# A change to a kernel

A Trainium2 kernel in Tile. Each change is traced through the code before it is run; then its result is given, and at the end why.

## The inputs

From the reference program:

~~~python
D_MODEL = 1024
BATCH = 1
SEQ = 256
DEPTH = 2
GRID_W = 64
CTX_LEN = 256
N_MIXERS = 3
N_CONV_LAYERS = (DEPTH + 2) // N_MIXERS
N_RET_LAYERS = (DEPTH + 1) // N_MIXERS
N_ATT_LAYERS = DEPTH // N_MIXERS
CONV_WIDTH = 31
RET_HEADS = 4
RET_QK_DIM = D_MODEL // RET_HEADS
RET_V_DIM = 2 * D_MODEL // RET_HEADS
RET_CHUNK = 128
ATT_Q_HEADS = 16
ATT_KV_HEADS = 4
ATT_HEAD_DIM = 64
ATT_WINDOW = 128
ATT_BLOCK = 128
FFN_HIDDEN = -(-8 * D_MODEL // (3 * 256)) * 256
ROPE_BASE = 10000.0
NORM_EPS = 1e-6
NEG_INF = -1e30
kernel_name = 'hybrid_conv_retention_swa_dit'
_drawn_inputs = setup_inputs
def setup_inputs(seed: int = 0) -> dict:
    key = jax.random.key(seed)
    ks = iter(jax.random.split(key, 32))
    nrm = lambda shape, scale: jax.random.normal(next(ks), shape, jnp.float32) * scale
    D = D_MODEL
    ret_proj = 2 * RET_HEADS * RET_QK_DIM + 2 * RET_HEADS * RET_V_DIM
    att_proj = (ATT_Q_HEADS + 2 * ATT_KV_HEADS) * ATT_HEAD_DIM
    gam = 1.0 - np.exp(np.linspace(np.log(1.0 / 32), np.log(1.0 / 512), RET_HEADS))
    dec_logit = jnp.asarray(np.log(gam / (1.0 - gam)), jnp.float32)
    return {
        'x': nrm((BATCH, SEQ, D), 1.0),
        'c': nrm((BATCH, D), 1.0),
        'ctx': nrm((BATCH, CTX_LEN, D), 1.0),
        'c_ctx': nrm((D,), 1.0),
        'ada_w': nrm((DEPTH, D, 6 * D), 0.5 * D ** -0.5),
        'ada_b': nrm((DEPTH, 6 * D), 0.01),
        'norm_mix': 1.0 + nrm((DEPTH, D), 0.02),
        'norm_ffn': 1.0 + nrm((DEPTH, D), 0.02),
        'conv_w1': nrm((N_CONV_LAYERS, D, 2 * D), D ** -0.5),
        'conv_b1': nrm((N_CONV_LAYERS, 2 * D), 0.01),
        'conv_dw': nrm((N_CONV_LAYERS, CONV_WIDTH, D), CONV_WIDTH ** -0.5),
        'conv_dw_b': nrm((N_CONV_LAYERS, D), 0.01),
        'conv_norm': 1.0 + nrm((N_CONV_LAYERS, D), 0.02),
        'conv_w2': nrm((N_CONV_LAYERS, D, D), D ** -0.5),
        'ret_w_in': nrm((N_RET_LAYERS, D, ret_proj), D ** -0.5),
        'ret_decay_f': dec_logit[None] + nrm((N_RET_LAYERS, RET_HEADS), 0.1),
        'ret_decay_b': dec_logit[None] + nrm((N_RET_LAYERS, RET_HEADS), 0.1),
        'ret_w_out': nrm((N_RET_LAYERS, RET_HEADS * RET_V_DIM, D), (RET_HEADS * RET_V_DIM) ** -0.5),
        'att_w_qkv': nrm((N_ATT_LAYERS, D, att_proj), D ** -0.5),
        'att_q_norm': 1.0 + nrm((N_ATT_LAYERS, ATT_HEAD_DIM), 0.02),
        'att_k_norm': 1.0 + nrm((N_ATT_LAYERS, ATT_HEAD_DIM), 0.02),
        'att_sink': nrm((N_ATT_LAYERS, ATT_Q_HEADS), 0.5),
        'att_w_o': nrm((N_ATT_LAYERS, ATT_Q_HEADS * ATT_HEAD_DIM, D), (ATT_Q_HEADS * ATT_HEAD_DIM) ** -0.5),
        'ffn_w_gu': nrm((DEPTH, D, 2 * FFN_HIDDEN), D ** -0.5),
        'ffn_w_down': nrm((DEPTH, FFN_HIDDEN, D), FFN_HIDDEN ** -0.5),
    }
def setup_inputs(seed=0):
    import zlib
    import numpy as np
    out = dict(_drawn_inputs(seed))
    spreads = {}
    factors = {'ada_b': 3.517,
     'norm_mix': 6.812,
     'norm_ffn': 6.538,
     'conv_b1': 8.0,
     'conv_dw_b': 8.0,
     'conv_norm': 8.0}
    for name, (base, spread) in spreads.items():
        noise = np.random.default_rng([zlib.crc32(name.encode()), seed]).standard_normal(out[name].shape)
        drawn = base * np.exp(spread * noise) if base else spread * noise
        out[name] = jnp.asarray(drawn.astype(out[name].dtype))
    for name, factor in factors.items():
        out[name] = (out[name] * factor).astype(out[name].dtype)
    return out
~~~

## The kernel

This version passes the check below. Parts that the changes do not touch are left out, as marked.

~~~python
from contextlib import ExitStack
import numpy as np
import concourse.bass as bass
from concourse import mybir
from concourse._compat import with_exitstack
F32 = mybir.dt.float32
F32R = mybir.dt.float32r
I32 = mybir.dt.int32
AF = mybir.ActivationFunctionType
ALU = mybir.AluOpType
PSUM = bass.MemoryType.PSUM
P = 128
D = 1024
KC = D // P
TOK = 256
TAPS = 31
PAD = TAPS // 2
HID = 2816
HC = HID // P
HEADS = 4
DK = 256
DV = 512
EPS = 1e-6
CST_W = 292
_SM = {}
_o = 0
for _n, _w in (("cT", 256), ("ab", 96), ("ng", 32), ("b1", 16), ("dw", KC * TAPS), ("dwb", 8),
               ("cn", 8), ("dec", 8)):
    _SM[_n] = (_o, _o + _w)
    _o += _w
SMALL_W = _o
ADA_PAIRS = [(f, 8 + f) for f in range(8)]
ADA_PAIRS += [(16 + 2 * i, 17 + 2 * i) for i in range(4)]
ADA_PAIRS += [(24 + f, 32 + f) for f in range(8)]
ADA_ROWS = (2, 4, 6, 8, 9, 17, 18, 19)
ADA_PE = [i for i in range(20) if i not in ADA_ROWS]
ROWS_AT = [(0, 2), (1, 1), (1, 1), (1, 1), (1, 1), (1, 1), (1, 1), (1, 1)]
K_PAIRS = 2
GROUPS = [0, 3, 3, 3, 3, 3, 6, 5]
POOL = [7, 7, 7, 7, 7, 7, 5, 4]
MAXG = 6
LATE = (5, 6, 7)
GLU_DVE = (7,)
TURN = [9, 1, 1, 2, 3, 9, 1, 5]
LO_AT = [18, 18, 20, 22]
W1_AHEAD = 3
CUT = 7
LO_DVE = (2, 3, 4, 5, 6, 7)
MEAN_AT = 4
Z4 = 2
WSPLIT = 4
K4 = 5
YW = TOK + 2 * PAD
W2_AT = 3
ADA_Z4 = (15, 16)
Z4_STEP = 9
PACC = 2
W2_FILL = 7
GATE_AT = 2
ADA_AUX = (10, 14, 17)
ADA_K4 = (11, 13, 14)
T2 = 5
CROW_AT = (5, 6)
GU_POOL = (0, 1)
W2_ENG = (1, 1)
CTX_AT = ((1, 3), (1, 4), (1, 6), (1, 7))
HD1 = 3
QK_POOL = (0, 1)
CTX1_AT = ((1, 2), (1, 3))
PIN_SPLIT = 1
V_POOL = 1
FFN_AT = (3, 3, 4, 2, 2)
OUT_W = 256
T3_W2 = (3, 4, 6, 7)
T3_DN = (2, 3, 4, 5)
@with_exitstack
def trunk_kernel(ctx: ExitStack, tc, x_in, ctx_in, cond, small, consts, rope, dist, ada, adas, adat,
                 w1a, w1b, dwd, w2, gu0, dn0, dn0l, wqk, wv, wg, wo, gu1, dn1, out):
    nc = tc.nc
    cp = ctx.enter_context(tc.tile_pool(name="cp", bufs=1))
    wp = ctx.enter_context(tc.tile_pool(name="wp", bufs=3))
    pA = ctx.enter_context(tc.tile_pool(name="pA", bufs=1))
    sp = ctx.enter_context(tc.tile_pool(name="sp", bufs=2))
    ps = ctx.enter_context(tc.tile_pool(name="ps", bufs=1, space=PSUM))
    pss = ExitStack()
    psa = pss.enter_context(tc.tile_pool(name="psa", bufs=1, space=PSUM))
    acc_pool = [psa, 4]
    cvs = ExitStack()
    cv = cvs.enter_context(tc.tile_pool(name="cv", bufs=1))
    def acc(name):
        return acc_pool[0].tile([P, 512], F32, tag="acc", name=name, bufs=acc_pool[1])
    def aux(name):
        return ps.tile([P, 512], F32, tag="aux", name=name, bufs=2)
    one = cp.tile([P, 1], F32, name="one")
    nc.gpsimd.memset(one, 1.0)
    tabl = cp.tile([P, 1], F32, name="tabl")
    nc.scalar.activation(tabl, one, AF.Silu)
    junk0 = cv.tile([P, 4, 2 * YW], F32, tag="z4", name="junk0", bufs=Z4).rearrange("p q t -> p (q t)")
    nc.scalar.dma_start(junk0[0:1, 0:2 * D], cond)
    sm = cp.tile([P, SMALL_W], F32, name="sm")
    nc.scalar.dma_start(sm, small)
    cst = cp.tile([P, CST_W], F32, name="cst")
    nc.scalar.dma_start(cst, consts)
    ident = cst[:, 0:128]
    sel = cst[:, 128:130]
    neg_mean0 = cst[:, 130:258]
    mean32 = cst[:, 258:290]
    sel2 = cst[:, 290:292]
    def smc(n):
        a, b = _SM[n]
        return sm[:, a:b]
    res = cp.tile([P, 4, D], F32, name="res")
    def load_tokens(src, t0):
        for t in range(2):
            nc.sync.dma_start(res[:, t0 + t, :], src[t * P:(t + 1) * P, :])
    crow0 = cv.tile([P, 4, 2 * YW], F32, tag="z4", name="crow0", bufs=Z4)
    crow0 = crow0.rearrange("p q t -> p (q t)")[:, 0:2 * D]
    for q in range(4):
        pc = aux("crow")
        for j in range(4):
            tc.keep_in_program_order(nc.tensor.matmul(pc[32 * j:32 * j + 32, :], one[0:1, :].to_broadcast([1, 32]),
                                 junk0[0:1, 512 * q:512 * q + 512], start=True, stop=True))
        nc.scalar.activation(crow0[:, 512 * q:512 * q + 512], pc, AF.Silu)
    load_tokens(x_in, 0)
    mods = [cp.tile([P, 48, 2], F32, name=f"mods{l}") for l in range(2)]
    modA = [[cp.tile([P, KC, 2], F32, name=f"modA{l}{j}") for j in range(2)] for l in range(2)]
    ab = smc("ab").rearrange("p (l c) -> p l c", l=2)
    ng = smc("ng").rearrange("p (l c) -> p l c", l=4)
    csil = cp.tile([P, KC, 32], F32, name="csil")
    nc.scalar.activation(csil.rearrange("p k c -> p (k c)"), smc("cT"), AF.Silu)
    pin = tc.keep_in_program_order
    def load(src, n=2048, name="w", also=lambda i: None):
        raw = wp.tile([P, 2048], F32, tag="raw", name="raw_" + name)
        also(nc.sync.dma_start(raw[:, :n], src))
        return raw
    def split_hi(raw, n, name, also=lambda i: None):
        out_ = []
        for c in range(0, n, 1024):
            m = min(1024, n - c)
            hi = wp.tile([P, 1024], F32R, tag="wh", name="wh_" + name, bufs=WSPLIT)
            lo = wp.tile([P, 1024], F32R, tag="wl", name="wl_" + name, bufs=WSPLIT)
            also(nc.scalar.activation(hi[:, :m], raw[:, c:c + m], AF.Copy))
            out_.append((hi, lo))
        return out_
    def split_lo(raw, n, parts, eng=None, also=lambda i: None):
        for i, (hi, lo) in enumerate(parts):
            c = 1024 * i
            m = min(1024, n - c)
            also((eng or nc.vector).tensor_tensor(lo[:, :m], raw[:, c:c + m], hi[:, :m].bitcast(F32), op=ALU.subtract))
    def weights(src, n=2048, name="w", also=lambda i: None, eng=None):
        raw = load(src, n, name)
        parts = split_hi(raw, n, name, also)
        split_lo(raw, n, parts, eng, also)
        return parts
    def weights_into(hi, lo, src, name, also=lambda i: None):
        raw = load(src, 2048, name)
        parts = [(hi[:, c:c + 1024], lo[:, c:c + 1024]) for c in (0, 1024)]
        for i, (a, b) in enumerate(parts):
            also(nc.scalar.activation(a, raw[:, 1024 * i:1024 * i + 1024], AF.Copy))
        split_lo(raw, 2048, parts, nc.gpsimd, also)
        return parts
    def kview(ws, width):
        per_ = 1024 // width
        def at(k, c=slice(0, None)):
            w = ws[k // per_]
            o = (k % per_) * width
            stop = width if c.stop is None else c.stop
            return w[0][:, o + c.start:o + stop], w[1][:, o + c.start:o + stop]
        return at
    def mm3(o, a, b, first, last, also=lambda i: None):
        also(nc.tensor.matmul(o, a[0], b[0], start=first, stop=False))
        also(nc.tensor.matmul(o, a[0], b[1], start=False, stop=False))
        also(nc.tensor.matmul(o, a[1], b[0], start=False, stop=last))
    def rsqrt(a, y, shape, also=lambda i: None):
        i1 = sp.tile(shape, I32, tag="rs_i", name="rs_i")
        nh = sp.tile(shape, F32, tag="rs_h", name="rs_h")
        tt = sp.tile(shape, F32, tag="rs_t", name="rs_t")
        also(nc.vector.tensor_scalar(i1, a.bitcast(I32), 1, None, op0=ALU.arith_shift_right))
        also(nc.vector.tensor_scalar(y.bitcast(I32), i1, -1.0, 1597463007.0, op0=ALU.mult, op1=ALU.add))
        also(nc.vector.tensor_scalar(nh, a, -0.5, None, op0=ALU.mult))
        for _ in range(3):
            also(nc.vector.tensor_tensor(tt, y, y, op=ALU.mult))
            also(nc.vector.tensor_tensor(tt, tt, nh, op=ALU.mult))
            also(nc.vector.scalar_tensor_tensor(y, tt, 1.5, y, op0=ALU.add, op1=ALU.mult))
    late_raw = []
    def ada_load(i, also=lambda i: None):
        if i in ADA_K4:
            raw = [sp.tile([P, 1024], F32, tag="k4", name=f"raw_ada{i}", bufs=K4) for _ in range(2)]
            for hf in range(2):
                also(nc.sync.dma_start(raw[hf], ada[ADA_PE.index(i), :, 1024 * hf:1024 * hf + 1024]))
        else:
            if late_raw:
                r = late_raw[0].tile([P, 2048], F32, tag="rawt", name=f"raw_ada{i}", bufs=2)
                also(nc.sync.dma_start(r, ada[ADA_PE.index(i)]))
            else:
                r = load(ada[ADA_PE.index(i)], name=f"ada{i}", also=also)
            raw = [r[:, 0:1024], r[:, 1024:2048]]
        return [r.rearrange("p (k c) -> p k c", c=256) for r in raw]
    def ada_sums(i, raw=None, get=aux, also=lambda i: None):
        raw = ada_load(i) if raw is None else raw
        pa = get(f"ada{i}")
        for k in range(KC):
            j = k % 4
            also(nc.tensor.matmul(pa[32 * j:32 * j + 32, 0:256], csil[:, k, :], raw[k // 4][:, j, :],
                                  start=(k < 4), stop=(k >= 4)))
        return pa
    def ada_rows(i, pa, also=lambda i: None):
        sb = sp.tile([P, 256], F32, tag="adasb", name="adasb", bufs=3)
        also(nc.scalar.activation(sb, pa[:, 0:256], AF.Copy))
        return sb
    def ada_cols(i, pa, sb, also=lambda i: None):
        for h in range(2):
            also(nc.tensor.matmul(pa[:, 256 + 2 * h:258 + 2 * h], sb[:, 128 * h:128 * h + 128], sel,
                                  start=True, stop=True))
    def ada_mods(i, pa, also=lambda i: None):
        for h in range(2):
            c = ADA_PAIRS[i][h]
            also(nc.scalar.activation(mods[0][:, c, :], pa[:, 256 + 2 * h:258 + 2 * h], AF.Identity,
                                      bias=ab[:, 0, c:c + 1]))
    def ada_block(i, raw=None):
        pa = ada_sums(i, raw)
        ada_cols(i, pa, ada_rows(i, pa))
        ada_mods(i, pa)
    def mod_scale(l, j, f0=0, f1=KC):
        c = 8 if j == 0 else 32
        g = ng[:, 2 * l + j, f0:f1].unsqueeze(2).to_broadcast([P, f1 - f0, 2])
        return nc.vector.scalar_tensor_tensor(modA[l][j][:, f0:f1, :], mods[l][:, c + f0:c + f1, :], 1.0, g,
                                              op0=ALU.add, op1=ALU.mult)
    def mod_AB(l, j, f, s):
        c = (0 if j == 0 else 24) + f
        return modA[l][j][:, f, s:s + 1], mods[l][:, c, s:s + 1]
    dr = ctx.enter_context(tc.tile_pool(name="dr", bufs=1, space=bass.MemoryType.DRAM))
    gate_rows = {}
    def gate_to_rows(l, j, also=lambda i: None):
        c = 16 if j == 0 else 40
        pt = aux(f"gr{l}{j}")
        cs = sp.tile([P, 2, KC], F32, tag="gcs", name="gcs")
        also(nc.scalar.activation(cs, mods[l][:, c:c + KC, :].rearrange("p c s -> p s c"), AF.Copy))
        also(nc.tensor.transpose(pt[0:16, 0:P], cs.rearrange("p s c -> p (s c)"), ident))
        sb = sp.tile([16, P], F32, tag="grow", name="grow")
        also(nc.scalar.activation(sb, pt[0:16, 0:P], AF.Copy))
        d = dr.tile([2, D], F32, name=f"grd{l}{j}")
        nc.sync.dma_start(d.rearrange("s (c p) -> (s c) p", p=P), sb)
        gate_rows[l, j] = d
    def gate_bc(l, j, s):
        g = sp.tile([P, D], F32, tag="k4", name=f"gate{l}{j}{s}", bufs=K4)
        nc.sync.dma_start(g, gate_rows[l, j][s:s + 1, :].to_broadcast([P, D]))
        return g
    def normed(tiles, xt=None, also=lambda i: None):
        n = len(tiles)
        outs = [xt[:, i, :] if xt is not None else sp.tile([P, D], F32, tag="k4", name="xn", bufs=K4)
                for i in range(n)]
        ss = sp.tile([P, n], F32, tag="ss", name="ss")
        for i, t in enumerate(tiles):
            also(nc.scalar.activation(outs[i], res[:, t, :], AF.Square, accum_out=ss[:, i:i + 1]))
        a = sp.tile([P, n], F32, tag="rs_a", name="rs_a")
        rstd = sp.tile([P, n], F32, tag="rstd", name="rstd")
# ... lines 258 to 262 left out
    def new_act(pool, name):
        return (pool.tile([P, KC, 512], F32R, tag="ah", name="ah_" + name),
                pool.tile([P, KC, 512], F32R, tag="al", name="al_" + name))
    def t2(name):
        return sp.tile([P, 512], F32, tag="t2", name=name, bufs=T2)
    def split_to(hi, lo, t, also=lambda i: None):
        also(nc.vector.tensor_copy(hi, t))
        also(nc.vector.tensor_tensor(lo, t, hi.bitcast(F32), op=ALU.subtract))
    def norm(l, j, s, tiles, h, c0):
        norm_T(l, j, s, normed(tiles), h, c0)
    def norm_T(l, j, s, xs, h, c0, also=lambda i: None):
        for _ in norm_parts(l, j, s, xs, h, c0, also):
            pass
    def norm_parts(l, j, s, xs, h, c0, also=lambda i: None, also_split=lambda i: None):
        w = P * len(xs)
        fb = 512 // w
        for f0 in range(0, KC, fb):
# ... lines 280 to 284 left out
            for fi in range(fb):
                A, B = mod_AB(l, j, f0 + fi, s)
# ... lines 287 to 289 left out
    def residual(t, n, pacc, gate, also=lambda i: None, c=None, w=512):
        c = 512 * n if c is None else c
        tmp = t2("rtmp")[:, 0:w]
        sl, o = slice(c, c + w), c - 512 * n
        also(nc.vector.tensor_tensor(tmp, pacc[:, o:o + w], gate[:, sl], op=ALU.mult))
        also(nc.vector.tensor_tensor(res[:, t, sl], res[:, t, sl], tmp, op=ALU.add))
    h = new_act(pA, "h0")
    load_tokens(ctx_in, 2)
    xn4 = cv.tile([P, 4, D], F32, tag="big", name="xn4")
    w1r, w1br, ada0 = {}, {}, {}
    def start_load(i):
        if i in ADA_ROWS:
            ada0[i] = [sp.tile([P, D], F32, tag="k4", name=f"raw_ada{i}", bufs=K4) for _ in range(2)]
            for c in range(2):
                pin(nc.sync.dma_start(ada0[i][c], adas[ADA_ROWS.index(i), :, D * c:D * c + D]))
        else:
            ada0[i] = ada_load(i, pin)
        if i < KC:
            w1r[i] = t2(f"raw_w1a{i}")
            pin(nc.sync.dma_start(w1r[i][:, 0:256 * K_PAIRS], w1a[i]))
    def w1_load(ch):
        if K_PAIRS <= ch < KC and ch not in w1br:
            w1br[ch] = load(w1b[ch - K_PAIRS], name=f"w1b{ch}", also=pin)
    def start_rows(f):
        for c in range(2):
            for s in range(2):
                pin(nc.vector.scalar_tensor_tensor(junk0[:, 0:D], ada0[f][c], 1.0, crow0[:, D * s:D * s + D],
                                                   op0=ALU.mult, op1=ALU.mult,
                                                   accum_out=mods[0][:, ADA_PAIRS[f][c], s:s + 1]))
                yield
        c0, c1 = ADA_PAIRS[f]
        m = mods[0][:, c0:c1 + 1:c1 - c0, :]
        bias = ab[:, 0, c0:c1 + 1:c1 - c0].unsqueeze(2).to_broadcast([P, 2, 2])
        pin(nc.vector.tensor_tensor(m, m, bias, op=ALU.add))
        yield
    xs = normed([0, 1], xn4[:, 0:2, :]) + normed([2, 3], xn4[:, 2:4, :])
    b1 = smc("b1")
    dw = smc("dw").rearrange("p (c t) -> p c t", c=KC)
    dwb = smc("dwb")
    cn = smc("cn")
    pa0 = [(acc(f"a{p}"), acc(f"g{p}")) for p in range(K_PAIRS)]
    w1a_w = {}
    def start_products(f, p):
        wh, wl = w1a_w[f]
        for g in range(2):
            c = slice(256 * p + 128 * g, 256 * p + 128 * g + 128)
            mm3(pa0[p][g], (wh[:, c], wl[:, c]), (h[0][:, f, :], h[1][:, f, :]), f == 0, f == KC - 1, pin)
    def start_sums(f):
        if f < KC and f not in ADA_ROWS:
            pa = ada_sums(f, ada0.pop(f), aux, pin)
            ada_mid0[f] = pa, ada_rows(f, pa, pin)
    def start_w(f):
        if f < KC:
            w1a_w[f] = split_hi(w1r[f], 256 * K_PAIRS, f"w1a{f}", pin)[0]
            split_lo(w1r[f], 256 * K_PAIRS, [w1a_w[f]], nc.gpsimd, pin)
    ada_mid0 = {}
    for n in range(3):
        start_load(n)
    start_sums(0)
    gens = {f: start_rows(f) for f in ADA_ROWS if f < 10}
    rows = [f for f in ADA_ROWS if f < 10 for _ in range(4)]
    def piece(n):
        for _ in range(min(n, len(rows))):
            next(gens[rows.pop(0)])
    for f in range(KC + 1):
        if f + 3 < KC:
            start_load(f + 3)
        elif f + 3 == KC:
            start_load(KC)
            w1_load(K_PAIRS)
            start_load(KC + 1)
            w1_load(K_PAIRS + 1)
        if f < KC:
            pt = aux("tr_start")
            for i in range(4):
                pin(nc.tensor.transpose(pt[:, P * i:P * i + P], xs[i][:, P * f:P * f + P], ident))
            if f == 1:
                start_products(0, 0)
            if f not in ADA_ROWS:
                ada_cols(f, *ada_mid0[f], pin)
                ada_mods(f, ada_mid0[f][0], pin)
            else:
                for _ in gens[f]:
                    pass
            pin(mod_scale(0, 0, f, f + 1))
            piece(ROWS_AT[f][0])
            t = t2("tmod")
            for s in range(2):
                A, B = mod_AB(0, 0, f, s)
                pin(nc.scalar.activation(t[:, TOK * s:TOK * s + TOK], pt[:, TOK * s:TOK * s + TOK], AF.Identity,
                                         scale=A, bias=B))
            if f == 0:
                start_w(0)
            split_to(h[0][:, f, :], h[1][:, f, :], t, pin)
            piece(ROWS_AT[f][1])
        if f > 1:
            start_products(f - 1, 0)
        start_sums(f + 1)
        start_w(f + 1)
        if f:
            start_products(f - 1, 1)
    yc = cv.tile([P, KC, 512], F32, tag="big", name="yc")
    def glu_gate(ch, pg):
        sg = cv.tile([P, 512], F32, tag="sg", name="sg", bufs=1)
        pin(nc.scalar.activation(sg, pg, AF.Sigmoid, bias=b1[:, KC + ch:KC + ch + 1]))
        return sg.rearrange("p (s t) -> p s t", s=2)
    def glu(ch, pa, sg):
        y = cv.tile([P, 2, YW], F32, tag="y", name="y", bufs=4)
        nc.gpsimd.memset(y[:, :, 0:PAD], 0.0)
        nc.gpsimd.memset(y[:, :, PAD + TOK:], 0.0)
        yv = y[:, :, PAD:PAD + TOK]
        av = pa.rearrange("p (s t) -> p s t", s=2)
        if ch in GLU_DVE:
            pin(nc.vector.scalar_tensor_tensor(yv, av, b1[:, ch:ch + 1], sg, op0=ALU.add, op1=ALU.mult))
        else:
            pin(nc.scalar.activation(yv, av, AF.Identity, bias=b1[:, ch:ch + 1]))
            pin(nc.gpsimd.tensor_tensor(yv, yv, sg, op=ALU.mult))
        return y
    def bounce_out(ch, y):
        yd = dr.tile([4, 32, 2 * YW], F32, name=f"yd{ch}")
        pin(nc.sync.dma_start(yd.rearrange("q c t -> (q c) t"), y.rearrange("p s t -> p (s t)")))
        return yd
    def bounce_in(ch, yd):
        n = GROUPS[ch]
        dg = cv.tile([P, MAXG, 4, 32], F32, tag="dg", name="dg", bufs=2)
        pin(nc.sync.dma_start(dg[:, :n], dwd[:, ch, :n]))
        z4 = cv.tile([P, 4, 2 * YW], F32, tag="z4", name="z4", bufs=Z4)
        w = 2 * YW - 3
        for s in range(4):
            pin(nc.sync.dma_start(z4[32 * s:32 * s + 32, :, 0:w], yd[:, :, s:s + w].rearrange("q c t -> c q t")))
        return z4, dg
    def dwconv_pe(ch, zd):
        cb = psa.tile([P, 512], F32, tag="cv", name=f"cv{ch}", bufs=2)
        n = GROUPS[ch]
        for g in range(n):
            z4, dg = zd
            for q in range(4):
                m = z4[:, q, :].rearrange("p (s t) -> p s t", s=2)[:, :, 4 * g:4 * g + TOK]
                pin(nc.tensor.matmul(cb[32 * q:32 * q + 32, :], dg[:, g, q, :], m,
                                     start=(g == 0), stop=(g == n - 1)))
        return cb
    def tap(ch, y, j):
        return y[:, :, j:j + TOK], dw[:, ch, j:j + 1]
    def dwconv_pool(ch, y, negm0):
        pacc = cv.tile([P, 2, TOK], F32, tag="pacc", name="pacc", bufs=PACC)
        a, w = tap(ch, y, TAPS - 1)
        pin(nc.scalar.activation(pacc, a, AF.Identity, scale=w, bias=dwb[:, ch:ch + 1]))
        for j in range(TAPS - POOL[ch], TAPS - 1):
            a, w = tap(ch, y, j)
            pr = cv.tile([P, 2, TOK], F32, tag="pr", name="pr", bufs=2)
            pin(nc.scalar.activation(pr, a, AF.Copy, scale=w))
            pin(nc.gpsimd.tensor_tensor(pacc, pacc, pr, op=ALU.add))
            if j == TAPS - POOL[ch] + 1:
                yield pacc
        if negm0 is not None:
            pin(nc.gpsimd.tensor_tensor(pacc, pacc, negm0.rearrange("p (s t) -> p s t", s=2), op=ALU.add))
        yield pacc
    def dwconv_dve(ch, y, pacc, cb, j0=0, j1=TAPS):
        late = ch in LATE
        dst = lacc[ch] if late else cb
        cacc = dst.rearrange("p (s t) -> p s t", s=2)
        b = 4 * GROUPS[ch]
        e = TAPS - POOL[ch]
        for j in range(max(b, j0), min(e, j1)):
            a, w = tap(ch, y, j)
            if j == b and (late or b == 0):
                pin(nc.vector.tensor_scalar(cacc, a, w, None, op0=ALU.mult))
            else:
                d = pacc if j >= b + TURN[ch] and (j - b) % 2 else cacc
                pin(nc.vector.scalar_tensor_tensor(d, a, w, d, op0=ALU.mult, op1=ALU.add))
        if j1 >= e:
            o = yc[:, ch, :].rearrange("p (s t) -> p s t", s=2)
            pin(nc.vector.tensor_tensor(o, pacc, cacc, op=ALU.add))
            if late:
                pin(nc.vector.tensor_tensor(o, o, cb.rearrange("p (s t) -> p s t", s=2), op=ALU.add))
    todo = [i for i in range(15, 20) if i not in ADA_ROWS]
    ada_raws = {}
    ada_mid = {}
    def begin(i):
        ada_mid[i] = ada_sums(i, ada_raws.pop(i), aux if i in ADA_AUX else acc, pin)
    def evict(i):
        ada_mid[i] = ada_mid[i], ada_rows(i, ada_mid[i], pin)
    def cols(i):
        ada_cols(i, *ada_mid[i], pin)
    def finish(i):
        ada_mods(i, ada_mid.pop(i)[0], pin)
    def fill_next():
        while len(ada_mid) > (1 if todo else 0):
            i = min(ada_mid)
            cols(i)
            finish(i)
        if todo:
            i = todo.pop(0)
            if i not in ada_raws:
                ada_raws[i] = ada_load(i, pin)
            begin(i)
            evict(i)
    pst = aux("stats")
    sqs = {}
    def square(ch):
        sqs[ch] = cv.tile([P, 512], F32, tag="sq", name="sq", bufs=2)
        pin(nc.scalar.activation(sqs[ch], yc[:, ch, :], AF.Square))
    def stats(ch):
        for i, src in enumerate((yc[:, ch, :], sqs.pop(ch))):
            q = 2 * (ch % 2) + i
            pin(nc.tensor.matmul(pst[32 * q:32 * q + 32, :], mean32, src, start=(ch < 2), stop=(ch >= KC - 2)))
    ys, zs4, cbs = {}, {}, {}
    def pair_half(ch, g, dst, w):
        c = slice(128 * g, 128 * g + 128)
        for k in range(KC):
            mm3(dst, w(k, c), (h[0][:, k, :], h[1][:, k, :]), k == 0, k == KC - 1, pin)
    def provisional_mean():
        pm = aux("mean0")
        pin(nc.tensor.matmul(pm, neg_mean0, yc[:, 0, :], start=True, stop=True))
        negm0 = t2("negm0")
        pin(nc.scalar.activation(negm0, pm, AF.Copy))
        return negm0
    def centre(c):
        pin(nc.gpsimd.tensor_tensor(yc[:, c, :], yc[:, c, :], negm0, op=ALU.add))
    w2r = {}
    w2p = {}
    def split_w2(n, i, eng=None, also=lambda i: None):
        raw = w2r[n, i]
        w2p[n, i] = split_hi(raw, 2048, f"w2_{n}{i}", also)
        split_lo(raw, 2048, w2p[n, i], eng, also)
    w1w = {}
    def w1_hi(ch):
        w1_load(ch)
        raw = w1br[ch]
        w1w[ch] = (raw, split_hi(raw, 2048, f"w1b{ch}", pin))
    def w1_lo(ch):
        raw, parts = w1w[ch]
        split_lo(raw, 2048, parts, nc.vector if ch in LO_DVE else nc.gpsimd, pin)
        w1w[ch] = kview(parts, 256)
    paccs = {}
    negm0 = None
    lacc = {}
    w1_hi(K_PAIRS)
    w1_lo(K_PAIRS)
    piece(len(rows))
    for f in (8, 9):
        for _ in gens[f]:
            pass
    sgs = [glu_gate(p, pa0[p][1]) if p == 0 else None for p in range(K_PAIRS)]
    for step in range(KC + 2):
        c = step - 2
        if step < KC:
# ... lines 537 to 539 left out
            else:
                pa, pg = acc(f"a{step}"), acc(f"g{step}")
                pair_half(step, 1, pg, w1w[step])
                sg = glu_gate(step, pg)
        if step == KC - 1:
            stats(0)
            stats(1)
            for i in LATE:
                lacc[i] = acc(f"lacc{i}")
        if c >= 0:
            if step == KC:
# ... lines 551 to 585 left out
            w1_hi(nxt)
        if step < KC:
            zs4[step] = None
            if GROUPS[step]:
                zs4[step] = bounce_in(step, bounce_out(step, ys[step]))
        if step == KC - 3:
            for i in (10, 11):
                ada_raws[i] = ada_load(i, pin)
            for i in range(2):
                w2r[0, i] = load(w2[0, i], name=f"w2_0{i}", also=pin)
        if step == KC - 1:
            for i, tag in ((12, "ah"), (13, "al")):
                t = pA.tile([P, 2048], F32, tag=tag, name=f"raw_ada{i}")
                pin(nc.sync.dma_start(t, ada[ADA_PE.index(i)]))
                ada_raws[i] = [t[:, 1024 * hf:1024 * hf + 1024].rearrange("p (k c) -> p k c", c=256) for hf in range(2)]
            ada_raws[14] = ada_load(14, pin)
        if step == Z4_STEP:
            for i in ADA_Z4:
                t = cv.tile([P, 4, 2 * YW], F32, tag="z4", name=f"raw_ada{i}", bufs=Z4).rearrange("p q t -> p (q t)")
                pin(nc.sync.dma_start(t[:, 0:2048], ada[ADA_PE.index(i)]))
                ada_raws[i] = [t[:, 1024 * hf:1024 * hf + 1024].rearrange("p (k c) -> p k c", c=256) for hf in range(2)]
            crow1 = [sp.tile([P, D], F32, tag="k4", name="crow1", bufs=K4) for s in range(2)]
            for s in range(2):
                pin(nc.sync.dma_start(crow1[s], cond[0:1, D * s:D * s + D].to_broadcast([P, D])))
        if 0 <= step - 1 < KC:
            parts = pool7 if step == KC else dwconv_pool(step - 1, ys[step - 1], negm0)
            for paccs[step - 1] in parts:
                pass
        if c >= 0:
            start = cut if step == KC - 1 else 0
            if nxt:
                dwconv_dve(c, ys[c], paccs[c], cbs[c], 0, LO_AT[c])
                w1_lo(nxt)
                start = LO_AT[c]
            dwconv_dve(c, ys.pop(c), paccs.pop(c), cbs.pop(c), start)
        elif nxt:
            w1_lo(nxt)
        if step == MEAN_AT + 1:
            for i in range(MEAN_AT - 1):
                centre(i)
        if MEAN_AT < step < KC:
            i = 2 * (step - MEAN_AT - 1)
            square(i)
            if step < KC - 1:
                square(i + 1)
        if step >= KC:
            if step == KC:
                finish(10)
                square(KC - 3)
                square(KC - 2)
                split_w2(0, 0, nc.gpsimd, pin)
            if step > KC:
                square(KC - 1)
    stats(KC - 1)
    srow = t2("srow")
    pin(nc.scalar.activation(srow, pst, AF.Copy))
    finish(11)
    evict(12)
    ptk = aux("stats_t")
    for t in range(4):
        pin(nc.tensor.matmul(ptk[:, 2 * t:2 * t + 2], srow[:, P * t:P * t + P], sel2, start=True, stop=True))
    pmd = aux("mean_bc")
    for q in range(4):
        pin(nc.tensor.matmul(pmd[32 * q:32 * q + 32, :], sel2[:, 0:1].to_broadcast([P, 32]), srow, start=True, stop=True))
    mb = cv.tile([P, 512], F32, tag="sq", name="mb", bufs=2)
    begin(13)
    cols(12)
    pin(nc.scalar.activation(mb, pmd, AF.Copy))
    evict(13)
    finish(12)
    for ch in range(KC):
        pin(nc.gpsimd.tensor_tensor(yc[:, ch, :], yc[:, ch, :], mb, op=ALU.subtract))
    st = cv.tile([P, 4, 2], F32, name="st")
    nc.vector.tensor_copy(st.rearrange("p t i -> p (t i)"), ptk[:, 0:8])
    md, vv = st[:, :, 0], st[:, :, 1]
    def token_row(cols, name):
        pb = aux(name)
        for t in range(4):
            pin(nc.tensor.matmul(pb[:, P * t:P * t + P], cols[:, t:t + 1].to_broadcast([P, P]), ident,
                                 start=True, stop=True))
        return pb
    mq = cv.tile([P, 4], F32, name="mq")
    va = cv.tile([P, 4], F32, name="va")
    rn = cv.tile([P, 4], F32, name="rn")
    nc.vector.tensor_tensor(mq, md, md, op=ALU.mult)
    nc.vector.scalar_tensor_tensor(va, vv, EPS, mq, op0=ALU.add, op1=ALU.subtract)
    rsqrt(va, rn, [P, 4])
    prs = token_row(rn, "rstd_bc")
    cols(13)
    finish(13)
    begin(14)
    evict(14)
    z = new_act(pA, "z")
    zts = {}
    def z_norm(ch):
        zts[ch] = t2("zt")
        pin(nc.vector.tensor_tensor(zts[ch], yc[:, ch, :], prs, op=ALU.mult))
    z_norm(0)
    for ch in range(KC):
        if ch + 1 < KC:
            z_norm(ch + 1)
        zs = t2("zs")
        nc.scalar.activation(zs, zts[ch], AF.Silu, scale=cn[:, ch:ch + 1])
        split_to(z[0][:, ch, :], z[1][:, ch, :], zs, pin)
        if ch == W2_AT:
            split_w2(0, 1, None, pin)
        if ch in CROW_AT:
            c = crow1[CROW_AT.index(ch)]
            pin(nc.scalar.activation(c, c, AF.Silu))
    cvs.close()
    pss.close()
    acc_pool[:] = [ctx.enter_context(tc.tile_pool(name="psb", bufs=1, space=PSUM)), 6]
    pB = ctx.enter_context(tc.tile_pool(name="pB", bufs=1))
    for i in range(2):
        w2r[1, i] = load(w2[1, i], name=f"w2_1{i}")
    late_raws = {17: load(adas[ADA_ROWS.index(17)], name="ada17", also=pin)}
    ads = ExitStack()
    ad = ads.enter_context(tc.tile_pool(name="ad", bufs=1))
    late_raw.append(ad)
    crow = ad.tile([P, 2, D], F32, name="crow")
    junk = ad.tile([P, D], F32, name="junk")
    for i in ADA_ROWS:
        if i > 17:
            late_raws[i] = ad.tile([P, 2048], F32, tag="rawt", name=f"raw_ada{i}", bufs=2)
            pin(nc.sync.dma_start(late_raws[i], adas[ADA_ROWS.index(i)]))
    def ada_next(i):
        l, c0 = (0, 40 + 2 * i) if i < 4 else (1, 2 * (i - 4))
        raw = ad.tile([P, 2048], F32, tag="rawt", name=f"raw_adat{i}", bufs=2)
        nc.sync.dma_start(raw, adat[i])
        raw = raw.rearrange("p (c k) -> p c k", c=2)
        both = l == 0 or c0 < 2 * KC
        for c in range(2):
            for s in range(2 if both else 1):
                pin(nc.vector.scalar_tensor_tensor(junk, raw[:, c, :], 1.0, crow[:, s, :], op0=ALU.mult, op1=ALU.mult,
                                                   accum_out=mods[l][:, c0 + c, s:s + 1]))
        for s in range(2 if both else 1):
            m = mods[l][:, c0:c0 + 2, s]
            pin(nc.vector.tensor_tensor(m, m, ab[:, l, c0:c0 + 2], op=ALU.add))
    def late_rows(i):
        raw = late_raws[i]
        c0, c1 = ADA_PAIRS[i]
        for c in range(2):
            for s in range(2):
                pin(nc.vector.scalar_tensor_tensor(junk, raw[:, D * c:D * c + D], 1.0, crow1[s], op0=ALU.mult, op1=ALU.mult,
                                                   accum_out=mods[0][:, (c0, c1)[c], s:s + 1]))
        m = mods[0][:, c0:c1 + 1:c1 - c0, :]
        bias = ab[:, 0, c0:c1 + 1:c1 - c0].unsqueeze(2).to_broadcast([P, 2, 2])
        pin(nc.vector.tensor_tensor(m, m, bias, op=ALU.add))
    adr = list(range(28))
    def fill_rows(n):
        for _ in range(min(n, len(adr))):
            ada_next(adr.pop(0))
    for n in range(2):
        pw = [acc(f"w2_{n}{t}") for t in range(4)]
        if n == 0:
            for i in late_raws:
                late_rows(i)
        if n:
            split_w2(n, 0, W2_ENG[0] and nc.gpsimd)
            split_w2(n, 1, W2_ENG[1] and nc.gpsimd)
            for s in range(2):
                nc.gpsimd.tensor_copy(crow[:, s, :], crow1[s])
        w = kview(w2p[n, 0] + w2p[n, 1], 512)
        order = ([(t, k) for k in range(KC) for t in range(4)] if n == 0
                 else [(t, k) for t in range(4) for k in range(KC)])
        for t, k in order:
            tk = slice(P * t, P * t + P)
            last = pin if n and t > 1 else (lambda i: None)
            mm3(pw[t], (z[0][:, k, tk], z[1][:, k, tk]), w(k), k == 0, k == KC - 1, last)
            if k == KC - 1:
                residual(t, n, pw[t], gates[t // 2], last)
            if (n, t, k) == (0, 3, GATE_AT):
                gate_to_rows(0, 0, pin)
                gates = [gate_bc(0, 0, 0), gate_bc(0, 0, 1)]
            if (t == 3 and k < W2_FILL) if n == 0 else (k == KC - 1 and t < 2):
                fill_next()
            if n and (t, k) == (1, KC - 1):
                while todo:
                    fill_next()
                fill_next()
                mod_scale(0, 1)
                h = new_act(pB, "h0f")
                x0 = normed([0, 1], None, pin)
            if n and t == 3:
                if k == 0:
                    parts = norm_parts(0, 1, 0, x0, h, 0, pin)
                if k in T3_W2:
                    next(parts)
    x1 = normed([2, 3], None, pin)
    nc.gpsimd.memset(mods[1], 0.0)
    gates = None
    def gu_products(j, w, pa, pb, c0, c1, parts=None):
        for g, dst in enumerate((pa, pb)):
            c = slice(128 * g, 128 * g + 128)
            for k in range(KC):
                mm3(dst[:, c0:c1], w(k, c), (h[0][:, k, c0:c1], h[1][:, k, c0:c1]), k == 0, k == KC - 1,
                    pin if parts else lambda i: None)
                if parts and (g, k) in CTX_AT:
                    next(parts)
    early = []
    groups = [(0, 8), (8, 8), (16, 6)]
    for gi, (j0, gn) in enumerate(groups):
        hid = new_act(pA, f"hid{gi}")
        for j in range(j0, j0 + gn):
            if j > 1:
                fill_rows(-(-len(adr) // max(1, 20 - j)))
            w = kview(weights(gu0[j], name=f"gu0_{j}", eng=nc.gpsimd if j in GU_POOL else None), 256)
            pa, pb = acc(f"fa{j}"), acc(f"fb{j}")
            early.append((j, w, pa, pb))
            if j == 0:
                gu_products(*early[0], 0, 256)
                continue
            if j == 1:
                gu_products(*early[1], 0, 256, norm_parts(0, 1, 1, x1, h, TOK, pin))
                for e in early:
                    gu_products(*e, 256, 512)
            else:
                gu_products(*early[0], 0, 512)
            for j, w, pa, pb in early:
                sa = t2("sa")
                nc.scalar.activation(sa, pa, AF.Silu)
                t = t2("hidt")
# ... lines 808 to 814 left out
        if not last:
            for n in range(2):
                pw = [acc(f"dn{gi}{n}{t}") for t in range(4)]
                for kh in range(2):
                    w = kview(weights(dn0[4 * gi + 2 * n + kh], name=f"dn0_{gi}{n}{kh}"), 512)
# ... lines 820 to 826 left out
        else:
            for n in range(2):
                pw = [acc(f"dnl{n}{t}") for t in range(4)]
                w = kview(sum((weights(dn0l[n, i], n=1024, name=f"dn0_l{n}{i}") for i in range(3)), []), 512)
                order = ([(t, k) for k in range(gn) for t in range(4)] if n == 0
                         else [(t, k) for t in range(4) for k in range(gn)])
                for t, k in order:
# ... lines 834 to 838 left out
                    if n and (t, k) == (1, gn - 1):
                        assert not adr
                        ads.close()
                        mod_scale(1, 0)
                        h = new_act(pB, "h1")
# ... lines 844 to 853 left out
    rt = ctx.enter_context(tc.tile_pool(name="rt", bufs=1))
    Wd = pA.tile([P, HEADS, 4, TOK], F32, tag="al", name="Wd")
    dec = smc("dec")
    lg = rt.tile([P, 8], F32, name="lg")
    def decay_logs():
        t8 = [rt.tile([P, 8], F32, name=f"t8_{i}") for i in range(4)]
# ... lines 860 to 872 left out
    def decay_tables():
        dt = []
        for i in range(2):
            d = sp.tile([P, 2, 512], F32, tag="k4", name="dist", bufs=K4)
# ... lines 877 to 894 left out
    def hs(k, t):
        tk = slice(P * t, P * t + P)
        return (h[0][:, k, tk], h[1][:, k, tk])
    def proj_half(dsts, w, kh, parts=None):
        for t, dst, c in dsts:
            for k in range(4):
                kk = 4 * kh + k
                mm3(dst, hs(kk, t), w(k, c), kk == 0, kk == KC - 1, pin if parts else lambda i: None)
                if parts and (t, k) in CTX1_AT:
                    next(parts)
    def proj(src, name, dsts, eng=None):
        for kh in range(2):
            proj_half(dsts, kview(weights(src[kh], name=f"{name}{kh}", eng=eng), 512), kh)
    def rope_q(pq, also=lambda i: None):
        qn = sp.tile([P, 2, 512], F32, tag="k4", name="qn", bufs=K4)
        for t in range(2):
            u = t2("ru")
            v5 = pq[t].rearrange("p (b r i) -> p b r i", b=4, r=2)
            u5 = u.rearrange("p (b r i) -> p b r i", b=4, r=2)
            s5 = rp[:, t, 1, :].rearrange("p (b r i) -> p b r i", b=4, r=2)
            for r in range(2):
                also(nc.vector.tensor_tensor(u5[:, :, r, :], v5[:, :, 1 - r, :], s5[:, :, r, :], op=ALU.mult))
            nc.vector.tensor_tensor(qn[:, t, :], pq[t], rp[:, t, 0, :], op=ALU.mult)
            nc.gpsimd.tensor_tensor(qn[:, t, :], qn[:, t, :], u, op=ALU.add)
        return qn
    oT = None
    gate = None
    for hd in range(HEADS):
        pq = [acc(f"qk{hd}{t}") for t in range(2)]
        pk = [acc(f"kc{hd}{t}") for t in range(2)]
        allc, kc_ = slice(0, 512), slice(256, 512)
        qk_x = [(t, pq[t], allc) for t in range(2)]
# ... lines 927 to 946 left out
        if hd == 0:
            decay_tables()
        pv_ = [acc(f"v{hd}{t}") for t in range(4)]
        proj(wv[hd], f"v{hd}", [(t, pv_[t], allc) for t in range(4)], nc.gpsimd if hd < V_POOL else None)
        vh_ = rt.tile([P, 4, DV], F32R, tag="vh", name="vh")
        vl_ = rt.tile([P, 4, DV], F32R, tag="vl", name="vl")
# ... lines 953 to 955 left out
        qT = [rt.tile([P, 2, TOK], F32R, tag=f"qT{i}", name="qT") for i in range(2)]
        kT = [rt.tile([P, 2, 2, TOK], F32R, tag=f"kT{i}", name="kT") for i in range(2)]
# ... lines 958 to 967 left out
        Ph = sp.tile([P, 4, TOK], F32R, tag="k4", name="Ph", bufs=K4)
        Pl = sp.tile([P, 4, TOK], F32R, tag="k4", name="Pl", bufs=K4)
        for s in range(2):
# ... lines 971 to 978 left out
            split_to(Ph[:, 2 * s:2 * s + 2, :], Pl[:, 2 * s:2 * s + 2, :], pt_)
        pg_ = [acc(f"g{hd}{t}") for t in range(2)]
        proj(wg[hd], f"g{hd}", [(t, pg_[t], allc) for t in range(2)])
        sg_ = sp.tile([P, 2, DV], F32, tag="k4", name="sgt", bufs=K4)
        for t in range(2):
            nc.scalar.activation(sg_[:, t, :], pg_[t], AF.Silu)
        if hd % 2 == 0:
            o4 = pA.tile([P, KC, 512], F32R, tag="ah", name="oT").rearrange("p k (b t) -> p b k t", b=2)
            oT = [o4[:, 0], o4[:, 1]]
        fin = hd == HEADS - 1
        keep = pin if fin else (lambda i: i)
        po = [acc(f"o{hd}{t}") for t in range(2)]
        for t in range(2):
            tk = slice(P * t, P * t + P)
            for m in range(4):
                mm3(po[t], (Ph[:, m, tk], Pl[:, m, tk]), (vh_[:, m, :], vl_[:, m, :]), m == 0, m == 3, keep)
        for t in range(2):
            ss = sp.tile([P, 1], F32, tag="ss", name="ss")
            keep(nc.scalar.activation(t2("junk"), po[t], AF.Square, accum_out=ss))
            a2 = sp.tile([P, 1], F32, tag="rs_a", name="rs_a")
            rstd = sp.tile([P, 1], F32, tag="rstd", name="rstd")
# ... lines 1000 to 1002 left out
        def o_split(t):
            pt = aux(f"oT{hd}{t}").rearrange("p (d t) -> p d t", d=4)
            for d in range(4):
                keep(nc.tensor.transpose(pt[:, d, :], sg_[:, t, P * d:P * d + P], ident))
            k0 = 4 * (hd % 2)
            dst = [o[:, k0:k0 + 4, P * t:P * t + P] for o in oT]
            keep(nc.scalar.activation(dst[0], pt, AF.Copy))
            keep(nc.vector.tensor_tensor(dst[1], pt, dst[0].bitcast(F32), op=ALU.subtract))
        def w_out(t, n, kh, k0=0, k1=4):
            tk = slice(P * t, P * t + P)
            for k in range(k0, k1):
                kk = 4 * kh + k
                mm3(pw[t][n], (oT[0][:, kk, tk], oT[1][:, kk, tk]), w[n, kh](k), kk == 0, kk == 7, keep)
            if kh == 1 and k1 == 4:
                residual(t, n, pw[t][n], gate, keep)
        if hd % 2 == 1:
            if gate is None:
                gate = gate_bc(1, 0, 0)
            pw = [[acc(f"wo{hd}{n}{t}") for n in range(2)] for t in range(2)]
        w = {}
        def w_load(n, kh):
            src, name = wo[hd // 2, n, kh], f"wo{hd}{n}{kh}"
            if fin and (n, kh) == (0, 1):
                p = weights_into(*[rt.tile([P, 2048], F32R, tag=v, name=name + v) for v in ("vh", "vl")], src, name, keep)
            else:
                p = weights(src, name=name, also=keep if kh else (lambda i: None), eng=nc.gpsimd if fin and not kh else None)
            w[n, kh] = kview(p, 512)
# ... lines 1030 to 1046 left out
        else:
# ... lines 1048 to 1061 left out
            g0 = weights_into(*[t.rearrange("p (k c) -> p k c", c=2048)[:, i] for t in
                                (pA.tile([P, 4096], F32R, tag="al", name="gu1_0"),) for i in range(2)], gu1[0, 0], "gu1_00", pin)
# ... lines 1064 to 1069 left out
    gate = gate_bc(1, 1, 0)
    py = [[acc(f"y{t}{n}") for n in range(2)] for t in range(2)]
    NB = HC // 2
    hids = {}
    def up_w(j):
        h4 = rt.tile([P, 2, 2, TOK], F32R, tag=f"kT{j % 2}", name="hidT")
        hids[j] = [h4[:, 0], h4[:, 1]]
        if j == 0:
            p = g0
        elif j == 1:
            p = weights(gu1[1, 0], name="gu1_10", eng=nc.gpsimd)
            p += weights_into(*[rt.tile([P, 2048], F32R, tag=v, name="gu1_11" + v) for v in ("vh", "vl")], gu1[1, 1], "gu1_11")
        else:
            p = weights(gu1[j, 0], name=f"gu1_{j}0") + weights(gu1[j, 1], name=f"gu1_{j}1")
        return kview(p, 512)
    def up_products(j, w, t, also=lambda i: None, between=None):
        pu = acc(f"u{j}{t}")
        for kk in range(KC):
            mm3(pu, hs(kk, t), w(kk), kk == 0, kk == KC - 1, also)
            for f in (between or {}).get(kk, ()):
                f()
        sa = t2("sa1")[:, 0:256]
        nc.scalar.activation(sa, pu[:, 0:256], AF.Silu)
        hn = t2("hn")[:, 0:256]
        nc.vector.tensor_tensor(hn, sa, pu[:, 256:512], op=ALU.mult)
        return hn
    def up_hidden(j, tiles, hns, also=lambda i: None):
        n = len(tiles)
        pt = aux(f"hT{j}").rearrange("p (d t) -> p d t", d=2)[:, :, 0:P * n]
        for i, hn in enumerate(hns):
            for d in range(2):
                also(nc.tensor.transpose(pt[:, d, P * i:P * i + P], hn[:, P * d:P * d + P], ident))
        dst = [a[:, :, P * tiles[0]:P * tiles[0] + P * n] for a in hids[j]]
        nc.scalar.activation(dst[0], pt, AF.Copy)
        nc.vector.tensor_tensor(dst[1], pt, dst[0].bitcast(F32), op=ALU.subtract)
    def up(j, w, tiles):
        up_hidden(j, tiles, [up_products(j, w, t) for t in tiles])
    def down(j, also=lambda i: None):
        hid = hids.pop(j)
        w = kview(weights(dn1[j], name=f"dn1_{j}"), 1024)
        for t in range(2):
            tk = slice(P * t, P * t + P)
            for n in range(2):
                c = slice(512 * n, 512 * n + 512)
                for k in range(2):
                    mm3(py[t][n], (hid[0][:, k, tk], hid[1][:, k, tk]), w(k, c),
                        j == 0 and k == 0, j == NB - 1 and k == 1, also)
                if j == NB - 1:
                    finish_out(t, n)
    def finish_out(t, n):
        w = OUT_W if t and n else 512
        for c in range(512 * n, 512 * n + 512, w):
            residual(t, n, py[t][n], gate, pin, c, w)
            pin(nc.sync.dma_start(out[P * t:P * t + P, c:c + w], res[:, t, c:c + w]))
# ... lines 1124 to 1130 left out
    for k in FFN_AT[1:3]:
        todo.setdefault(k, []).append(lambda: next(parts))
    hn[1, 0] = up_products(1, uw[1], 0, pin, todo)
    hn[0, 1] = up_products(0, uw[0], 1, pin, {FFN_AT[3]: [lambda: up_hidden(1, [0], [hn[1, 0]], pin)]})
# ... lines 1135 to 1139 left out
        for tiles in ([0], [1]) if j == NB - 1 else ([0, 1],):
# ... lines 1141 to 1143 left out
_OUTS = [((TOK, D), "float32")]
def _blk(w, kc, cols):
    return np.ascontiguousarray(w.reshape(kc, P, cols).transpose(1, 0, 2)).reshape(P, kc * cols)
def _chunks_t(v):
    a = v.reshape(v.shape[:-1] + (v.shape[-1] // P, P))
    return np.moveaxis(a, -1, 0)
def _shape_constants():
# ... lines 1151 to 1165 left out
    CC = np.concatenate([np.cos(ar), np.cos(ar), np.cos(ac), np.cos(ac)], 1)
    SS = np.concatenate([-np.sin(ar), np.sin(ar), -np.sin(ac), np.sin(ac)], 1)
# ... lines 1168 to 1175 left out
def kernel(**inputs):
# ... lines 1177 to 1185 left out
    def put(n, a):
        s, e = _SM[n]
        small[:, s:e] = a.reshape(P, e - s)
# ... lines 1189 to 1203 left out
    at = np.concatenate([i["ada_w"][0][:, 40 * P:], i["ada_w"][1]], 1)
# ... lines 1205 to 1214 left out
    def nblk(w, kb, n):
        K, N = w.shape
        a = w.reshape(K // (P * kb), kb, P, N // n, n).transpose(3, 0, 2, 1, 4)
        return np.ascontiguousarray(a).reshape(N // n, K // (P * kb), P, kb * n)
# ... lines 1219 to 1236 left out
    cst, rope, dist = _shape_constants()
    vals = dict(x=i["x"][0], ctx=i["ctx"][0], cond=cond, small=small, consts=cst, rope=rope, dist=dist, ada=ada, adas=adas, adat=adat,
                w1a=w1a, w1b=w1b, dwd=dwd, w2=w2, gu0=gu0, dn0=dn0, dn0l=dn0l, wqk=wqk, wv=wv, wg=wg, wo=wo, gu1=gu1, dn1=dn1)
    nc = _bacc.Bacc("TRN2", target_bir_lowering=False, num_devices=1)
    arrays, args = {}, []
    for name, a in vals.items():
        a = np.ascontiguousarray(a)
        arrays[f"in_{name}_dram"] = a
        args.append(nc.dram_tensor(f"in_{name}_dram", a.shape, mybir.dt.from_np(a.dtype), kind="ExternalInput").ap())
    for j, (shape, dtype) in enumerate(_OUTS):
        dt = mybir.dt.from_np(np.dtype(dtype))
        args.append(nc.dram_tensor(f"out_{j}_dram", shape, dt, kind="ExternalOutput").ap())
# ... lines 1249 to 1253 left out
~~~

## The check

Each version is built for the chip and then run in the instruction-level simulator with its race detector on. The run must end, and the outputs must be finite and agree with the reference within bounds. A version can fail by a data race, a semaphore race, a deadlock, NaN or inf, wrong values, a read of memory that it has not written, or a refusal by the build. The simulator fills memory that was never written with NaN and refuses most reads of bytes that still belong to an earlier tile. Tile gives a tile its slot at its first write; tiles of one tag take their slots in the order in which the code first writes them, while other ready work may be reordered; a deadlock over slots is found when the kernel is built.

## Change 1, to the kernel above

~~~diff
--- before.py
+++ after.py
@@ -82,13 +82,10 @@
     pA = ctx.enter_context(tc.tile_pool(name="pA", bufs=1))
     sp = ctx.enter_context(tc.tile_pool(name="sp", bufs=2))
     ps = ctx.enter_context(tc.tile_pool(name="ps", bufs=1, space=PSUM))
-    pss = ExitStack()
-    psa = pss.enter_context(tc.tile_pool(name="psa", bufs=1, space=PSUM))
-    acc_pool = [psa, 4]
     cvs = ExitStack()
     cv = cvs.enter_context(tc.tile_pool(name="cv", bufs=1))
     def acc(name):
-        return acc_pool[0].tile([P, 512], F32, tag="acc", name=name, bufs=acc_pool[1])
+        return ps.tile([P, 512], F32, tag="acc", name=name, bufs=6)
     def aux(name):
         return ps.tile([P, 512], F32, tag="aux", name=name, bufs=2)
     one = cp.tile([P, 1], F32, name="one")
@@ -419,7 +416,7 @@
             pin(nc.sync.dma_start(z4[32 * s:32 * s + 32, :, 0:w], yd[:, :, s:s + w].rearrange("q c t -> c q t")))
         return z4, dg
     def dwconv_pe(ch, zd):
-        cb = psa.tile([P, 512], F32, tag="cv", name=f"cv{ch}", bufs=2)
+        cb = acc(f"cv{ch}")
         n = GROUPS[ch]
         for g in range(n):
             z4, dg = zd
@@ -693,8 +690,6 @@
             c = crow1[CROW_AT.index(ch)]
             pin(nc.scalar.activation(c, c, AF.Silu))
     cvs.close()
-    pss.close()
-    acc_pool[:] = [ctx.enter_context(tc.tile_pool(name="psb", bufs=1, space=PSUM)), 6]
     pB = ctx.enter_context(tc.tile_pool(name="pB", bufs=1))
     for i in range(2):
         w2r[1, i] = load(w2[1, i], name=f"w2_1{i}")
~~~

### Trace

1. The diff in order.
   - Hunk 1 removes `pss`, `psa` and `acc_pool`. `acc(name)` now takes tag "acc" from `ps` with `bufs=6`.
   - Hunk 2 makes `cb = acc(f"cv{ch}")`, where it was tag "cv" of `psa` with two buffers.
   - Hunk 3 removes `pss.close()` and the opening of `psb` with six "acc" slots.
   - No shape, index, or DMA is altered.

2. Space. Each tile is [P, 512] F32, which is 2048 bytes per partition, one bank. `aux` has 2 banks and `acc` has 6, together 8. Before: 2 + 4 + 2 = 8, then 2 + 6 = 8. The Trainium skill's PSUM page gives 8 banks of 2 KiB, so the sum fits exactly. DRAM and SBUF pools are unchanged.

3. Names and closing order. The printed users of the pool names were `acc`, `dwconv_pe` and the close lines, and all are rewritten. `cvs.close()` stays, and `cv` now opens after `ps`. No PSUM pool is opened or closed midway, so no bank is handed between pools. Uses inside the omitted 551-585 cannot be read.

4. First trips. `pa0` takes a0, g0, a1, g1: four live tiles. No cv tile exists yet, so four of six slots are used. At step 0 `glu_gate` has read g0 and `glu` reads a0. At step 2 the new pair a2 and g2 comes after the first pairs are consumed.

5. Can cv0 stall the shared tag? `GROUPS[0]` is 0, so `dwconv_pe(0, ...)` runs no matmul. The first write is VectorE's `tensor_scalar(cacc, a, w, ...)` under `b == 0`, at step 2. Tiles a3 and g3, written by TensorE at step 3, now stand behind it in the tag. That VectorE write needs `ys[0]` and earlier VectorE work, nothing from step 3. The result is at worst a delay for TensorE.

6. Middle trip, step 4. Live are a4 and g4 plus the cv tile of channel 2. `GROUPS[2]` is 3: twelve matmuls, one per quadrant and group, with `start=(g == 0)`. The PSUM page says the clear covers the bank in the written quadrant, so each quadrant starts its own group. VectorE then adds into `cb`, and the final add into `yc` reads it. No other tile lives in that bank until its accesses are done.

7. Late trips. At step 7 three `lacc` tiles are named, but a slot is taken only at first write: lacc5 for channel 5, lacc6 and lacc7 for the next two. Live there: a7, g7, lacc5, possibly lacc6, and at most two cv tiles, together six if old limits held at the same moment. At the last step: ada 11, ada 12, lacc7 and cv7 are four. Ada 10 and 14 use `aux` per `ADA_AUX`.

8. Could merging two queues of slots form a cycle? At any point of code order, if live acc tiles were at most four and live cv tiles at most two, the union is at most six. First writes of one tag follow code order, so no later tile can take a slot that an earlier one needs. The earliest unscheduled instruction is therefore always able to proceed. A cycle would need the former schedule to rely on a later read to free an acc or a cv slot, with that read also depending on a tile of the other tag behind it. No printed line has this form; the placement of `dwconv_pe` and `cut` in 551-585 is left out.

9. After the close. `pw` takes four slots for n = 0; `fill_next` adds ada 15 and then 16, neither in `ADA_AUX`. That is six at most, equal to the former `psb` count. Ada 12 and 13 are read by `finish(12)` and `finish(13)` earlier, and every `cb` by the `yc` adds, so nothing from the convolution holds a slot. Later phases ask for the same "acc" tag with six slots as before.

10. Stale bits or data. Reused banks carry written-bits from earlier matmuls. Every `mm3` group opens with `first`, `ada_sums` starts all four quadrants with `k < 4`, and `lacc` is opened by `tensor_scalar` under `late`, a plain overwrite. The start flags and overwrites cover each reuse.

11. Bank collisions. Two live tiles never share a bank. A new tile in a freed slot waits for all accessors of the old one, across engines. The extra sharing between convolution and products adds such waits but no unguarded pair.

12. Weighing. The riskiest access is VectorE's first write of cv0 and of `lacc` in a tag that TensorE also opens. It closes on code-order first writes plus the union bound of 4 + 2 slots. The remaining doubt is a slot cycle in the omitted lines. The forecast is that the version passes.

Verdict before the run: it passes the check (chance of passing: 88 in 100).

### Result

The version passed the check.

## Why change 1 passed

A near version deadlocked:

~~~text
DeadlockException: Deadlock detected!
Tile u20_7379 (needed by I-7380, InstMatmult from kernel.py::176) is waiting for a slot of tag 'acc' of pool 'ps' (bufs=4); all of that tag's slots are held by y00_7140, y01_7141, y10_7142, y11_7143.
Tile wh_dn1_1_7446 (needed by I-7448, InstActivation from kernel.py::147) is waiting for a slot of tag 'wh' of pool 'wp' (bufs=4); all of that tag's slots are held by wh_gu1_20_7361, wh_gu1_20_7364, wh_gu1_21_7371, wh_gu1_21_7374.
Tile raw_dn1_2_7564 (needed by I-7565, InstDMACopy from kernel.py::139) is waiting for a slot of tag 'raw' of pool 'wp' (bufs=3); all of that tag's slots are held by raw_dn1_1_7444, raw_gu1_30_7479, raw_gu1_31_7489.
[cut]
~~~

From that version to this one:

~~~diff
--- before.py
+++ after.py
@@ -83,16 +83,8 @@
     sp = ctx.enter_context(tc.tile_pool(name="sp", bufs=2))
     ps = ctx.enter_context(tc.tile_pool(name="ps", bufs=1, space=PSUM))
-    pss = ExitStack()
-    psa = pss.enter_context(tc.tile_pool(name="psa", bufs=1, space=PSUM))
-    late_ps = []
-    turn = [0]
     cvs = ExitStack()
     cv = cvs.enter_context(tc.tile_pool(name="cv", bufs=1))
     def acc(name):
-        if late_ps:
-            turn[0] += 1
-            if turn[0] % 6 in (1, 2):
-                return late_ps[0].tile([P, 512], F32, tag="acc2", name=name, bufs=2)
-        return ps.tile([P, 512], F32, tag="acc", name=name, bufs=4)
+        return ps.tile([P, 512], F32, tag="acc", name=name, bufs=6)
     def aux(name):
         return ps.tile([P, 512], F32, tag="aux", name=name, bufs=2)
@@ -425,5 +417,5 @@
         return z4, dg
     def dwconv_pe(ch, zd):
-        cb = psa.tile([P, 512], F32, tag="cv", name=f"cv{ch}", bufs=2)
+        cb = acc(f"cv{ch}")
         n = GROUPS[ch]
         for g in range(n):
@@ -699,6 +691,4 @@
             pin(nc.scalar.activation(c, c, AF.Silu))
     cvs.close()
-    pss.close()
-    late_ps.append(ctx.enter_context(tc.tile_pool(name="psb", bufs=1, space=PSUM)))
     pB = ctx.enter_context(tc.tile_pool(name="pB", bufs=1))
     for i in range(2):
~~~

The near version deadlocked in the last feed-forward phase. `py = [[acc(f"y{t}{n}") for n in range(2)] for t in range(2)]` makes four accumulators. `down(0)` writes them first, and only `finish_out` at `j == NB - 1` reads them, with NB = 22 // 2 = 11. Until then every block still needs `pu = acc(f"u{j}{t}")`.

With `bufs=6` on one tag, 4 y tiles leave 2 slots, and these cycle because each pu is released after the Silu and the multiply.

The near version also had 6 banks in that phase, but split them: 4 in "acc" of `ps`, 2 in "acc2", chosen by `turn[0] % 6 in (1, 2)` regardless of lifetime. The message shows y00, y01, y10 and y11 holding all four "acc" slots while u20 waits. Their release needs the last block, which comes after u20. The waits on wh and raw are likely consequences of this.

The rule comes from the message and the stated slot rule: a tile waits only for slots of its own tag, so a free acc2 slot cannot help.

For the convolution, the passing run shows that the shared tag schedules. Whether 4 + 2 is the exact peak there is not shown by the printed lines.

On a chip. No chip run of this version is shown, and a pass in the simulator leaves that open.

The trace in hindsight. The forecast was right. The bank sum in step 2 and the pw plus ada 15 and 16 count in step 9 hold: 4 + 2 = 6. Steps 8 and 12 carried the forecast through a conditional bound of 4 + 2. Step 9 covered the decisive phase only with "Later phases ask for the same "acc" tag with six slots as before". That is true, but the four y tiles against the u tiles were never counted. Step 12 ranked cv0 and `lacc` as the riskiest, while the near run deadlocked over the y tiles. Steps 4, 7 and 8 leaned on left-out lines for the order of a, g, cv and lacc tiles. The pass settles the slot-cycle doubt, since a deadlock over slots is found when the kernel is built.

To carry over. When a change merges or splits the slots of one PSUM tag, count for each phase the tiles that live across the whole loop against the bufs of their own tag, and check that a slot remains for each tile that the loop needs before they are released.
